# A change to a kernel

A Trainium2 kernel in Tile. Each change is traced through the code before it is run; then its result is given, and at the end why.

## The inputs

From the reference program:

~~~python
D_MODEL = 1024
BATCH = 1
SEQ = 256
DEPTH = 2
CHUNK = 64
Q_BLOCK = 128
RMS_EPS = 1e-6
D_FF = 2816
POOL_WINDOWS = (2, 4, 8, 16)
POOL_GROUP = D_MODEL // 8
POOL_WIDTH = POOL_GROUP * len(POOL_WINDOWS)
FOX_HEADS = 8
FOX_HEAD_DIM = D_MODEL // (2 * FOX_HEADS)
FOX_WIDTH = FOX_HEADS * FOX_HEAD_DIM
AB_IN = POOL_WIDTH + 3 * FOX_WIDTH + FOX_HEADS
AB_MIX = POOL_WIDTH + FOX_WIDTH
MLA_HEADS = 16
MLA_NOPE = 64
MLA_ROPE = 32
MLA_V = 64
MLA_Q_LORA = 256
MLA_KV_LORA = 128
MLA_IN = MLA_Q_LORA + MLA_KV_LORA + MLA_ROPE
ROPE_THETA = 10000.0
N_EVEN = (DEPTH + 1) // 2
N_ODD = DEPTH // 2
N_A_LAYERS = DEPTH // 2
N_B_LAYERS = DEPTH - N_A_LAYERS
EPS = 1e-6
NEG = -1e30
M_HEADS = 8
M_DV = D_MODEL // M_HEADS
M_DQK = M_DV // 2
M_CHUNK = 64
N_QH = 16
N_KVH = 4
HEAD_DIM = 64
CMP_BLOCK = 32
CMP_STRIDE = 16
CMP_HIDDEN = 256
SEL_BLOCK = 64
SEL_TOPK = 16
WINDOW = 512
Q_BLOCK_2 = 64
FORCE_SCORE = 1e4
_drawn_inputs = setup_inputs
def setup_inputs(seed=0):
    out = dict(first_inputs(seed))
    for name, value in second_inputs(seed + 1).items():
        if name != "x":
            out[name + "_2"] = value
    return out
def setup_inputs(seed=0):
    import zlib
    import numpy as np
    out = dict(_drawn_inputs(seed))
    spreads = {}
    factors = {'mla_q_norm': 6.131,
     'mla_kv_norm': 4.02,
     'ffn_norm_2': 3.245,
     'a_g_head_2': 5.45,
     'kv_norm_2': 8.0,
     'cmp_pe_2': 8.0,
     'k_norm_2': 8.0,
     'b_q_norm_2': 8.0}
    for name, (base, spread) in spreads.items():
        noise = np.random.default_rng([zlib.crc32(name.encode()), seed]).standard_normal(out[name].shape)
        drawn = base * np.exp(spread * noise) if base else spread * noise
        out[name] = __import__('jax').numpy.asarray(drawn.astype(out[name].dtype))
    for name, factor in factors.items():
        out[name] = (out[name] * factor).astype(out[name].dtype)
    return out
~~~

## The kernel

This version passes the check below. Parts that the changes do not touch are left out, as marked.

~~~python
from contextlib import ExitStack
import numpy as np
import concourse.bass as bass
import concourse.tile as tile
from concourse import mybir
from concourse._compat import with_exitstack
F32 = mybir.dt.float32
F32R = mybir.dt.float32r
BF = mybir.dt.bfloat16
I32 = mybir.dt.int32
AF = mybir.ActivationFunctionType
ALU = mybir.AluOpType
AX = mybir.AxisListType
PSUM = bass.MemoryType.PSUM
P = 128
# ... lines 16 to 21 left out
EPS = 1e-6
# ... lines 23 to 51 left out
class Unit:
    def __init__(self, hi, lo, k0, n):
        self.hi, self.lo, self.k0, self.n = hi, lo, k0, n
    def at(self, k, a, b):
        o = (k - self.k0) * self.n
        return self.hi[:, o + a:o + b], self.lo[:, o + a:o + b]
class K:
    def __init__(self, tc, ctx):
        self.tc, self.nc, self.ctx = tc, tc.nc, ctx
        e = ctx.enter_context
        self.cst = e(tc.tile_pool(name="cst", bufs=1))
        self.raw = e(tc.tile_pool(name="raw", bufs=NRAW))
        self.spl = e(tc.tile_pool(name="spl", bufs=NSPL))
        self.xt = e(tc.tile_pool(name="xt", bufs=2))
        self.tmp = e(tc.tile_pool(name="tmp", bufs=2))
        self.mm = e(tc.tile_pool(name="mm", bufs=6, space=PSUM))
        self.tr = e(tc.tile_pool(name="tr", bufs=2, space=PSUM))
        self.plan, self.made = [], []
        self.used = self.freed = 0
    def mat(self, w, c0, c1, k0, k1):
        n = c1 - c0
        if (k1 - k0) * n > UNIT:
            for k in range(k0, k1, UNIT // n):
                self.mat(w, c0, c1, k, k + UNIT // n)
            return
        src = w[k0 * P:k1 * P, c0:c1].rearrange("(c p) n -> p c n", p=P)
        self.plan.append(((k1 - k0) * n, k0, n, [(lambda r: r.rearrange("p (c n) -> p c n", n=n), src)], None))
    def pump(self, n=NSPL):
        nc = self.nc
        while len(self.made) < len(self.plan) and len(self.made) < self.freed + n:
            size, k0, n, srcs, cuts = self.plan[len(self.made)]
# ... lines 83 to 91 left out
            self.made.append(Unit(hi, lo, k0, n))
    def take(self):
        self.pump()
        self.used += 1
        return self.made[self.used - 1]
    def free(self, n=None):
        self.freed = self.used if n is None else self.freed + n
        self.pump()
    def mm3(self, out, x, w, start, stop):
        mm = self.nc.tensor.matmul
        (xh, xl), (wh, wl) = x, w
        mm(out, xh, wh, start=start, stop=False)
        mm(out, xh, wl, start=False, stop=False)
        mm(out, xl, wh, start=False, stop=stop)
    def ws3(self, out, w, x, start, stop):
        mm = self.nc.tensor.matmul
        (xh, xl), (wh, wl) = x, w
        mm(out, wh, xh, start=start, stop=False)
        mm(out, wh, xl, start=False, stop=False)
        mm(out, wl, xh, start=False, stop=stop)
    def pair(self):
        return self.xt.tile([P, 8, T], F32R, name="xh"), self.xt.tile([P, 8, T], F32R, name="xl")
    def bank(self):
        return self.mm.tile([P, 512], F32, name="bank")
# ... lines 116 to 124 stand in the diff
        for it in range(3):
            o = y if it < 2 else out
            if n == 1:
                v.tensor_scalar(a, y, y, u, op0=ALU.mult, op1=ALU.mult)
                v.tensor_scalar(o, a, -1.5, y, op0=ALU.add, op1=ALU.mult)
                continue
            v.tensor_mul(a, y, y)
            v.tensor_mul(a, a, u)
            v.tensor_scalar(a, a, -1.5, None, op0=ALU.add)
            v.tensor_mul(o, a, y)
    def split(self, hi, lo, src):
        self.nc.scalar.copy(hi, src)
        self.nc.vector.tensor_sub(lo, src, hi.bitcast(F32))
    def rms(self, rs, src, n, gain=None):
        nc = self.nc
        junk = self.tmp.tile([P, D], BF, name="junk", bufs=1)
        nc.scalar.activation(junk[:, :n], src, AF.Square, accum_out=rs)
        self.rsqrt(rs, rs, 1, 1.0 / n, EPS)
# ... lines 143 to 146 left out
    def turn(self, t, q):
        nc = self.nc
        xh, xl, _, gain, _ = self.nx
        o = slice(t * P, (t + 1) * P)
        c = slice(q * 4, q * 4 + 4)
        with self.first_up():
            ps = self.tbank().rearrange("p (c n) -> p c n", c=4)
            for i in range(4):
                nc.tensor.transpose(ps[:, i, :], self.H[:, t, (q * 4 + i) * P:(q * 4 + i + 1) * P], self.ident)
            xg = self.tmp.tile([P, 4, P], F32, name="xg")
            nc.vector.tensor_mul(xg, ps, gain[:, c].unsqueeze(2).to_broadcast([P, 4, P]))
            self.split(xh[:, c, o], xl[:, c, o], xg)
    def lead(self):
# ... lines 160 to 162 left out
        xh, xl = self.pair()
        rs = self.tmp.tile([P, 2], F32, name="rs")
        self.nx = (xh, xl, rs, *self.gains.pop(0))
    def scales(self, t):
        _, _, rs, _, final = self.nx
        r = rs[:, t:t + 1]
# ... lines 169 to 176 left out
        r1 = pool.tile([P, 2], F32, name="r1", bufs=2)
        self.rms(r1[:, 0:1], h, D)
        junk = self.tmp.tile([P, D], BF, name="junk", bufs=1)
        nc.scalar.activation(junk, g, AF.Square, scale=r1[:, 0:1], accum_out=r1[:, 1:2])
        self.rsqrt(r, r1[:, 1:2], 1, 1.0 / D, EPS)
        nc.vector.tensor_mul(r, r, r1[:, 0:1])
        nc.scalar.mul(h, g, r1[:, 0:1])
    def first(self, us, dots, then=None):
        n = len(us) // 4
        with self.in_order():
            for i, u in enumerate(us):
                dots(u, 0)
                if i in (n - 1, 2 * n - 1):
                    self.turn(1, (i + 1) // n - 1)
            self.scales(1)
            for i, u in enumerate(us):
                dots(u, 1)
# ... lines 194 to 203 stand in the diff
                for n in range(2):
                    add(0, n)
                    if not self.nx:
                        self.store(0, n)
            k = len(us) - 2
            for i, u in enumerate(us[:k]):
                for n in range(2):
                    dots(u, 1, n)
                if i < 2 and self.nx:
                    self.turn(0, i)
            if self.nx:
                self.scales(0)
            for n in range(2):
                for u in us[k:]:
                    dots(u, 1, n)
                with self.first_up():
                    add(1, n)
                if not self.nx:
                    self.store(1, n)
        self.free()
# ... lines 224 to 226 left out
    def rows(self, cols, out=None):
        nc = self.nc
        ps = self.tbank()[:, :T]
        for t in range(2):
            nc.tensor.transpose(ps[:, t * P:(t + 1) * P], cols[:, t:t + 1].to_broadcast([P, P]), self.ident)
        nc.scalar.copy(out, ps[:out.shape[0]])
    def plan_ffn(self, wg, wu, wd, extra={}):
        for j in range(5):
            for w in (wg, wu):
                self.mat(w, j * 512, j * 512 + 512, 0, 8)
            if j in extra:
                extra[j]()
        for q in range(4):
            srcs = [(lambda r, z=z: r.rearrange("p (c z n) -> p c z n", z=2, n=256)[:, :, z, :],
                     w[q * 256:(q + 1) * 256, 2560:].rearrange("(c p) n -> p c n", p=P))
                    for z, w in enumerate((wg, wu))]
            self.plan.append((UNIT, q * 2, 512, srcs, None))
        self.mat(wd, 0, D, 0, 22)
    def ffn(self, hooks=None):
        nc = self.nc
        xh, xl, rs = self.nx[:3]
        tk = [slice(0, P), slice(P, T)]
        with ExitStack() as ctx:
            hp = ctx.enter_context(self.tc.tile_pool(name="hT", bufs=1))
# ... lines 251 to 253 left out
            def flush():
                for _ in range(len(late)):
                    late.pop(0)()
            def act(j, t, g, u, w):
                s = self.tmp.tile([P, 512], F32, name="sil")
                nc.scalar.activation(s[:, :w], g, AF.Silu, scale=rs[:, t:t + 1])
                nc.vector.scalar_tensor_tensor(s[:, :w], u, rs[:, t:t + 1], s[:, :w], op0=ALU.mult, op1=ALU.mult)
                def turn():
                    n = w // P
                    pt = self.tbank().rearrange("p (c n) -> p c n", c=4)
                    for c in range(n):
                        nc.tensor.transpose(pt[:, c, :], s[:, c * P:(c + 1) * P], self.ident)
                    self.split(hh[:, j * 4:j * 4 + n, tk[t]], hl[:, j * 4:j * 4 + n, tk[t]], pt[:, :n, :])
                late.append(turn)
            def dots(ps, us, t):
                for u in us:
                    for k in range(u.k0, u.k0 + 2):
                        self.mm3(ps, (xh[:, k, tk[t]], xl[:, k, tk[t]]), u.at(k, 0, 512), k == 0, k == 7)
            us = [self.take() for _ in range(4)]
            ps = [[self.bank(), self.bank()] for _ in range(2)]
            self.first(us, lambda u, t: dots(ps[0][t], [u], t))
            for _ in range(4):
                u = self.take()
                for t in range(2):
                    dots(ps[1][t], [u], t)
                self.free()
# ... lines 280 to 283 left out
            for j in range(1, 6):
                pair = []
                for _ in range(2 if j < 5 else 1):
                    ps = [self.bank(), self.bank()]
                    pair.append(ps)
                    for q in range(4):
                        u = self.take()
                        for t in range(2):
                            dots(ps[t], [u], t)
                        flush()
                        self.free()
# ... lines 295 to 301 left out
            ys = [[self.bank(), self.bank()] for _ in range(2)]
            def down(u, t, n):
                k = u.k0
                self.mm3(ys[t][n], (hh[:, k, tk[t]], hl[:, k, tk[t]]), u.at(k, n * 512, n * 512 + 512), k == 0, k == 21)
            def add(t, n):
                h = self.H[:, t, n * 512:(n + 1) * 512]
                nc.vector.scalar_tensor_tensor(h, ys[t][n], 0.5, h, op0=ALU.mult, op1=ALU.add)
            for i in range(17):
                u = self.take()
                for t in range(2):
                    for n in range(2):
                        down(u, t, n)
                if i % 4 == 1:
                    flush()
                self.free()
# ... lines 317 to 323 stand in the diff
            k = u.k0
# ... lines 325 to 344 stand in the diff
        nc.vector.scalar_tensor_tensor(out, x, 0.0, a, op0=ALU.min, op1=ALU.subtract)
    def three(self, pool, src, sign):
        nc = self.nc
        out = pool.tile([P, T], BF, name="three")
        nc.vector.memset(out, 0.0)
        r = self.tmp.tile([P, 512], F32, name="sil")[:8].rearrange("p (a t) -> p a t", a=2)
        b = pool.tile([8, T], BF, name="threeb")
        nc.vector.tensor_scalar(r[:, 0], src, sign, None, op0=ALU.mult)
        nc.vector.tensor_copy(out[0:8], r[:, 0])
        nc.vector.tensor_sub(r[:, 1], r[:, 0], out[0:8])
# ... lines 355 to 358 left out
    def cumsum_rows(self, lf):
        nc = self.nc
        ps = self.tbank()
        tri2 = self.c[:, C_TRI:C_TRI + T]
        nc.tensor.matmul(ps[:8, :T], lf[:, 0, :], tri2, start=True, stop=False, skip_group_check=True)
        nc.tensor.matmul(ps[:8, P:T], lf[:, 1, :], tri2[:, :P], start=False, stop=True, skip_group_check=True)
        return ps[:8, :T]
    def attention(self, pool, heads, q, k, v, yh, yl, y0, mask, extra=None, scale=None, fill=None):
# ... lines 367 to 370 left out
        def logits(p):
            p0 = self.bank()[:, :T].rearrange("p (j s) -> p j s", j=2)
            p1 = self.bank().rearrange("p (j s) -> p j s", j=2)
# ... lines 374 to 381 left out
            m2 = mask.unsqueeze(1).to_broadcast([P, 2, P])
# ... lines 383 to 385 left out
        def soft(p):
            p0, p1 = S[p]
            st = pool.tile([P, 3, 4], F32, name="st", bufs=3)
            nc.vector.tensor_reduce(st[:, 0, 0:2], p0, axis=AX.X, op=ALU.max, negate=True)
            nc.vector.tensor_reduce(st[:, 0, 2:4], p1, axis=AX.X, op=ALU.max, negate=True)
            if scale is not None:
                for t in range(2):
                    nc.vector.tensor_scalar(st[:, 0, 2 * t:2 * t + 2], st[:, 0, 2 * t:2 * t + 2], scale[:, t:t + 1], None,
                                            op0=ALU.mult)
            sc = [1.0, 1.0] if scale is None else [scale[:, 0:1], scale[:, 1:2]]
            e0 = pool.tile([P, 2, P], F32, name="e0", bufs=2)
            e1 = pool.tile([P, 2, T], F32, name="e1", bufs=2)
            for j in range(2):
                nc.scalar.activation(e0[:, j], p0[:, j], AF.Exp, bias=st[:, 0, j:j + 1], scale=sc[0],
                                     accum_out=st[:, 1, j:j + 1])
                nc.scalar.activation(e1[:, j], p1[:, j], AF.Exp, bias=st[:, 0, 2 + j:3 + j], scale=sc[1],
                                     accum_out=st[:, 1, 2 + j:3 + j])
            nc.vector.reciprocal(st[:, 2], st[:, 1])
            nc.gpsimd.tensor_mul(e0, e0, st[:, 2, 0:2].unsqueeze(2).to_broadcast([P, 2, P]))
            nc.gpsimd.tensor_mul(e1, e1, st[:, 2, 2:4].unsqueeze(2).to_broadcast([P, 2, T]))
            S[p] = [e0, e1]
        def turn(p):
            e0, e1 = S[p]
            S[p] = []
            for j in range(2):
                pt = self.tbank()[:, :384]
                nc.tensor.transpose(pt[:, 0:P], e0[:, j], self.ident)
                nc.tensor.transpose(pt[:, P:T], e1[:, j, :P], self.ident)
                nc.tensor.transpose(pt[:, T:384], e1[:, j, P:], self.ident)
                et = pool.tile([P, 384], F32, name="et", bufs=3)
                (nc.vector.tensor_copy if j else nc.scalar.copy)(et, pt)
                S[p].append(et)
        def values(p):
            po = self.bank()[:, :T]
# ... lines 420 to 425 left out
            self.split(yh[:, y0 + p, :], yl[:, y0 + p, :], po)
        for s in range(pairs + 2):
# ... lines 428 to 435 left out
            if 0 <= s - 1 < pairs:
                turn(s - 1)
    def plan_fox(self, w, wp, wo):
        self.mat(w, 1536, 2056, 0, 8)
        for c in (512, 1024, 0):
            self.mat(w, c, c + 512, 0, 8)
# ... lines 442 to 444 left out
    def cols3(self, xh, xl, n, us=None, c0=0, free=True):
        us = us or [self.take() for _ in range(4)]
        for c in range(c0, c0 + n):
            ps = self.bank()[:, :T]
            for u in us:
                for k in range(u.k0, u.k0 + 2):
                    self.ws3(ps, u.at(k, c * P, c * P + P), (xh[:, k, :], xl[:, k, :]), k == 0, k == 7)
            yield c, ps
        if free:
            self.free()
    def fox(self, bias):
        nc = self.nc
        xh, xl, rs = self.nx[:3]
        with ExitStack() as ctx:
            pool = ctx.enter_context(self.tc.tile_pool(name="fox", bufs=1))
            v = pool.tile([P, 2, 512], F32, name="v")
            lf = pool.tile([P, 2, 8], F32, name="lf")
            pv = [[self.bank(), self.bank()] for _ in range(2)]
            def dots(u, t):
                k = u.k0
                for n in range(2):
# ... lines 466 to 475 stand in the diff
            qT = pool.tile([P, 4, T], F32, name="qT")
            kz = pool.tile([P, 8, T], F32, name="kz")
            nc.gpsimd.memset(kz, 0.0)
            for c, ps in self.cols3(xh, xl, 4):
                if c == 0:
                    self.rows(rs, rb)
                nc.vector.scalar_tensor_tensor(qT[:, c, :], ps, 0.125, rb, op0=ALU.mult, op1=ALU.mult)
            f3 = None
            for c, ps in self.cols3(xh, xl, 4):
                if c == 1:
                    f3 = self.three(pool, self.cumsum_rows(lf), -1.0)
# ... lines 487 to 489 left out
            yh, yl = self.pair()
# ... lines 491 to 495 left out
            nc.vector.reciprocal(inv, self.c[:, C_CNT:C_CNT + 16])
            us = [self.take() for _ in range(4)]
            def pool_in(g0):
                for g, ps in self.cols3(xh, xl, 2, us, g0, g0 == 2):
# ... lines 500 to 507 left out
                    df = self.tmp.tile([P, 512], F32, name="sil")[:, :T]
                    nc.vector.scalar_tensor_tensor(df, s[:, 16:], 1.0 / w, u[:, 16:], op0=ALU.mult, op1=ALU.subtract)
                    nc.vector.tensor_mul(df[:, :w], s[:, 16:16 + w], inv[:, :w])
                    nc.vector.tensor_sub(df[:, :w], df[:, :w], u[:, 16:16 + w])
                    self.split(yh[:, g, :], yl[:, g, :], df)
            def pooled():
                wp = self.take()
                for g in range(4):
                    ps = self.bank()[:, :T]
                    self.ws3(ps, wp.at(g, 0, P), (yh[:, g, :], yl[:, g, :]), True, True)
                    y = self.tmp.tile([P, 512], F32, name="sil")[:, :T]
                    nc.scalar.mul(y, ps, self.g[:, G_PS + g:G_PS + g + 1])
                    self.split(yh[:, g, :], yl[:, g, :], y)
                self.free()
            self.attention(
                pool, 8, lambda h, t: qT[:, h // 2, t * P:(t + 1) * P], lambda h: kz[:, h, :],
                lambda h, s: v[:, s, h * 64:h * 64 + 64], yh, yl, 4, self.mcb,
                extra=lambda h: (self.sel[:, h, :], f3), fill={0: lambda: pool_in(0), 1: lambda: pool_in(2), 3: pooled})
            self.mix_out(yh, yl)
    def plan_mla(self, w, wq, wkv, wo):
        self.mat(w, 0, 416, 0, 8)
# ... lines 529 to 540 left out
    def rope_tables(self, positions):
# ... lines 542 to 545 left out
        with self.tc.tile_pool(name="rope", bufs=1) as pool:
            pi = pool.tile([P, T], I32, name="pi")
            nc.sync.dma_start(pi, positions.to_broadcast([P, T]))
# ... lines 549 to 551 left out
            v.tensor_scalar(ang, ang, self.c[:, C_FRQ:C_FRQ + 1], None, op0=ALU.mult)
            v.tensor_scalar(n, ang, 1.0 / (2 * np.pi), 12582912.0, op0=ALU.mult, op1=ALU.add)
            v.tensor_scalar(n, n, -12582912.0, None, op0=ALU.add)
# ... lines 555 to 558 left out
            for c in (c1, c2, c3):
                v.scalar_tensor_tensor(ang, n, -c, ang, op0=ALU.mult, op1=ALU.add)
# ... lines 561 to 563 left out
            v.tensor_scalar(self.sin, self.sin, self.c[:, C_SGN:C_SGN + 1], None, op0=ALU.mult)
            v.tensor_scalar(ang, ang, float(np.pi / 2), None, op0=ALU.add)
            v.tensor_scalar(n, ang, float(np.pi), None, op0=ALU.is_gt)
            v.scalar_tensor_tensor(ang, n, -two_pi, ang, op0=ALU.mult, op1=ALU.add)
            v.tensor_scalar(ang, ang, lim, -lim, op0=ALU.min, op1=ALU.max)
            nc.scalar.activation(self.cos, ang, AF.Sin)
    def rope(self, out, ps, n):
        nc = self.nc
        sw = self.tmp.tile([P, 512], F32, name="sil")[:, :T]
# ... lines 573 to 576 left out
    def mla(self):
        nc = self.nc
        xh, xl, rs = self.nx[:3]
        with ExitStack() as ctx:
# ... lines 581 to 595 left out
            def latent_kv(t):
# ... lines 597 to 601 left out
                def turn():
                    pt = self.tbank()[:, :P]
                    nc.tensor.transpose(ptr[:32, o], cn[:, t, 384:], self.ident)
                    nc.tensor.transpose(pt, cn[:, t, 256:384], self.ident)
                    nc.scalar.mul(ch[:, 2, o], pt, gc[:, 2:3])
                    nc.vector.scalar_tensor_tensor(cl[:, 2, o], pt, gc[:, 2:3], ch[:, 2, o].bitcast(F32), op0=ALU.mult,
                                                   op1=ALU.subtract)
                return turn
            def latent_q(t):
                o = slice(t * P, (t + 1) * P)
                nc.vector.tensor_copy(cn[:, t, :256], pq[t])
                def turn():
                    pt = self.tbank()[:, :T].rearrange("p (c n) -> p c n", c=2)
                    for c in range(2):
                        nc.tensor.transpose(pt[:, c, :], cn[:, t, c * P:(c + 1) * P], self.ident)
                    for c in range(2):
                        nc.scalar.mul(ch[:, c, o], pt[:, c], gc[:, c:c + 1])
                        nc.vector.scalar_tensor_tensor(cl[:, c, o], pt[:, c], gc[:, c:c + 1], ch[:, c, o].bitcast(F32),
                                                       op0=ALU.mult, op1=ALU.subtract)
                return turn
            def proj(u, t, kv):
                ps, o, n = (pk[t], 256, 416) if kv else (pq[t], 0, 256)
                for k in range(u.k0, u.k0 + 2):
                    self.mm3(ps, (xh[:, k, t * P:(t + 1) * P], xl[:, k, t * P:(t + 1) * P]), u.at(k, o, n), k == 0, k == 7)
            us = [self.take() for _ in range(4)]
            with self.in_order():
                for u in us:
                    proj(u, 0, True)
                    if u.k0 == 2:
                        self.turn(1, 0)
                turns = [latent_kv(0)]
                proj(us[0], 0, False)
                self.turn(1, 1)
                self.scales(1)
                for u in us[1:3]:
                    proj(u, 0, False)
                with self.first_up():
                    for u in us:
                        proj(u, 1, True)
                    turns.append(latent_kv(1))
                proj(us[3], 0, False)
                with self.first_up():
                    turns.append(latent_q(0))
                for i, u in enumerate(us):
# ... lines 646 to 657 left out
            def queries(i):
                us = [self.take(), self.take()]
                def dots(a):
                    ps = self.bank()[:, :T]
                    for z, u in enumerate(us):
                        self.ws3(ps, u.at(z, a, a + P), (ch[:, z, :], cl[:, z, :]), z == 0, z == 1)
                    return ps
                for c in range(2):
                    ps = dots(512 + c * P)
                    qr = self.tmp.tile([P, 512], F32, name="sil")[:, :T]
# ... lines 668 to 671 left out
                    for z in range(2):
                        ps = dots((2 * c + z) * P)
# ... lines 674 to 676 left out
                self.free()
            def keys(i, then=None):
                u = self.take()
                nc.scalar.copy(kT[64:96, 8 * i:8 * i + 4, :], kr.unsqueeze(1).to_broadcast([32, 4, T]))
                nc.vector.tensor_copy(kT[64:96, 8 * i + 4:8 * i + 8, :], kr.unsqueeze(1).to_broadcast([32, 4, T]))
                for c in range(4):
                    ps = self.bank()[:, :T]
# ... lines 684 to 687 left out
                    if then and c == 1:
                        then()
                for t in range(2):
                    ps = self.bank()
# ... lines 692 to 694 left out
                self.free()
# ... lines 696 to 699 left out
            queries(0)
            for t in range(2):
                r = rq[:, t:t + 1]
                norm(r, cn[:, t, :256], t, 256)
                nc.vector.tensor_scalar(r, r, 96 ** -0.5, None, op0=ALU.mult)
            yh, yl = self.pair()
            self.attention(
                pool, 16, lambda h, t: qT[:, h, t * P:(t + 1) * P], lambda h: kT[:, h, :],
                lambda h, s: v[:, s, h * 64:h * 64 + 64], yh, yl, 0, self.mmb, scale=rq,
                fill={0: lambda: keys(1), 1: lambda: queries(1)})
            self.mix_out(yh, yl)
# ... lines 711 to 717 stand in the diff
            self.mm3(ps, (xh[:, k, t * P:(t + 1) * P], xl[:, k, t * P:(t + 1) * P]), u.at(k, n0, n1), k == 0, k == 7)
    def tok3(self, xh, xl, ps, us, n0, n1):
        for t in range(2):
            for u in us:
                self.dots2(xh, xl, ps[t], u, t, n0, n1)
    def mlstm(self, bias):
        nc = self.nc
        mm = nc.tensor.matmul
        xh, xl, rs = self.nx[:3]
        with ExitStack() as ctx:
            pool = ctx.enter_context(self.tc.tile_pool(name="mlstm", bufs=1))
            rb = pool.tile([P, T], F32, name="rb")
# ... lines 730 to 743 stand in the diff
                pf = self.tbank()
                mm(pf[:, 0:8], tri, lf[:, 0, :], start=True, stop=True, skip_group_check=True)
                mm(pf[:, 8:16], one, lf[:, 0, :], start=True, stop=False, skip_group_check=True)
                mm(pf[:, 8:16], tri, lf[:, 1, :], start=False, stop=True, skip_group_check=True)
                F = pool.tile([P, 2, 8], F32, name="F")
                nc.vector.tensor_copy(F.rearrange("p a b -> p (a b)"), pf[:, :16])
                a = pool.tile([P, 2, 8], F32, name="a")
                nc.vector.tensor_sub(a, li, F)
                pa = self.tbank()
                for t in range(2):
                    nc.tensor.transpose(pa[:8, t * P:(t + 1) * P], a[:, t, :], self.ident)
# ... lines 755 to 762 left out
                em = pool.tile([P, 2, 8], F32, name="em")
                emf = em.rearrange("p a b -> p (a b)")
                nc.vector.tensor_add(emf, pm[:, :16], F.rearrange("p a b -> p (a b)"))
                nc.scalar.activation(emf, emf, AF.Exp, scale=-1.0)
                return a, m3, em
# ... lines 768 to 770 left out
            for c, ps in self.cols3(xh, xl, 4):
                if c == 0:
                    self.rows(rs, rb)
                if c == 2:
                    a, m3, em = decay()
                for j in range(2):
                    o = slice(64 * j, 64 * j + 64)
                    nc.vector.scalar_tensor_tensor(qz[o, 2 * c + j, :], ps[o], 0.125, rb[o], op0=ALU.mult, op1=ALU.mult)
            for c, ps in self.cols3(xh, xl, 4):
# ... lines 780 to 782 left out
            for n in range(2):
                ps = [self.bank(), self.bank()]
                for _ in range(4):
                    u = self.take()
                    self.tok3(xh, xl, ps, [u], 0, 512)
                    self.free()
                for t in range(2):
                    nc.scalar.mul(v1[:, t, n * 4:n * 4 + 4, :128], ps[t].rearrange("p (h d) -> p h d", h=4), rs[:, t:t + 1])
            y = pool.tile([P, 2, D], F32, name="y")
            yh, yl = self.pair()
            mt2 = self.mtb.unsqueeze(1).to_broadcast([P, 2, P])
            S = {}
            def weigh(h):
                pe = self.bank()[:, :384]
                mm(pe[:, :T], self.sel[:, h, :], m3, start=True, stop=False, skip_group_check=True)
                mm(pe[:, T:], self.sel[:, h, :], m3[:, P:], start=False, stop=False, skip_group_check=True)
                for o in (0, T):
                    mm(pe[:, o:o + P], self.identb, self.mtb, start=False, stop=True, skip_group_check=True)
                pq = self.bank()[:, :384]
                c = h // 2
                mm(pq[:, :T], kT[:, c, :P], qz[:, h, :], start=True, stop=True, skip_group_check=True)
                mm(pq[:, T:], kT[:, c, P:], qz[:, h, P:], start=True, stop=True, skip_group_check=True)
                w = pool.tile([P, 384], F32, name="w", bufs=3)
                nc.scalar.activation(w[:, :T], pe[:, :T], AF.Exp, bias=a[:, 0, h:h + 1])
                nc.scalar.activation(w[:, T:], pe[:, T:], AF.Exp, bias=a[:, 1, h:h + 1])
                nc.vector.tensor_mul(w, w, pq)
                S[h] = w
            def apply(h, pn, i):
                w = S.pop(h)
                o = slice(i * 129, i * 129 + 129)
# ... lines 813 to 835 stand in the diff
                for t in range(2):
                    o = slice(t * P, (t + 1) * P)
                    ps = self.tbank().rearrange("p (c n) -> p c n", c=4)[:, :n]
                    for i in range(n):
                        nc.tensor.transpose(ps[:, i, :], y[:, t, (h0 + i) * P:(h0 + i + 1) * P], self.ident)
# ... lines 841 to 869 stand in the diff
    def kv(self, ctx, w2):
        nc = self.nc
        per = self.ctx.enter_context(self.tc.tile_pool(name="per", bufs=1))
        self.kT = per.tile([P, 2, 2, T], F32, name="kTs")
        self.vv = per.tile([P, 2, 2, T], F32, name="vvs")
        self.kc = per.tile([P, 4, 32], F32, name="kcs")
        self.vc = per.tile([P, 4, 64], F32, name="vcs")
        self.kq = per.tile([P, 3], F32, name="kq")
        nc.vector.tensor_scalar(self.kq, self.g[:, G_KN:G_KN + 3], self.g[:, G_QN:G_QN + 1], 0.125, op0=ALU.mult, op1=ALU.mult)
        nc.gpsimd.memset(self.kc, 0.0)
        cp = self.cp = ctx.enter_context(self.tc.tile_pool(name="cmp", bufs=1))
# ... lines 881 to 884 left out
        xh, xl, rs = self.nx[:3]
        with ExitStack() as inner:
            pool = inner.enter_context(self.tc.tile_pool(name="kv", bufs=1))
            kns = []
            def branch(b, ps):
                for t in range(2):
                    nc.scalar.mul(self.vv[:, t, b, :], ps[t][:, T:], rs[:, t:t + 1])
                    kn = pool.tile([P, 4, 64], F32, name="kn", bufs=4)
                    self.head_norm(kn, ps[t][:, :T].rearrange("p (h d) -> p h d", d=64), rs[:, t:t + 1], 4)
                    kns.append((b, t, kn))
            def turn():
                b, t, kn = kns.pop(0)
                pt = self.tbank()[:, :T].rearrange("p (c n) -> p c n", c=2)
                for c in range(2):
                    nc.tensor.transpose(pt[:, c, :], kn[:, 2 * c:2 * c + 2, :].rearrange("p h d -> p (h d)"), self.ident)
                nc.vector.tensor_scalar(self.kT[:, :, b, t * P:(t + 1) * P], pt, self.kq[:, 1 + b:2 + b], None, op0=ALU.mult)
            ps = [self.bank(), self.bank()]
            self.first([self.take() for _ in range(4)], lambda u, t: self.dots2(xh, xl, ps[t], u, t, 0, 512))
            branch(0, ps)
            ps = [self.bank(), self.bank()]
            for _ in range(4):
                u = self.take()
                self.tok3(xh, xl, ps, [u], 0, 512)
                self.free()
            branch(1, ps)
            self.lead()
            for q in range(2):
                self.turn(0, q)
            self.scales(0)
            rb = pool.tile([P, T], F32, name="rb")
            self.rows(rs, rb)
            for c, ps in self.cols3(xh, xl, 4):
# ... lines 917 to 921 left out
                if c > 0:
                    turn()
            turn()
    def plan_cmp(self, w1):
        self.mat(w1, 0, 256, 0, 16)
    def cmp_build(self, b):
# ... lines 928 to 932 left out
        for i in range(2):
            src = self.tk[:, b, :, 16 * i:16 * i + 240].rearrange("p h (c j s) -> p j h c s", j=8, s=2)[..., 0]
            pe = self.pe[:, b * 16 + 8 * i:b * 16 + 8 * i + 8]
            ex = self.tmp.tile([P, 512], F32, name="sil").rearrange("p (j h c) -> p j h c", h=4, c=16)[:, :, :, :15]
            nc.vector.tensor_add(ex, src, pe.unsqueeze(2).unsqueeze(3).to_broadcast([P, 8, 4, 15]))
            self.split(*[e[:, 8 * i:8 * i + 8, :, :15] for e in self.ex], ex)
    def cmp_prod(self, b, late):
        nc = self.nc
        ps = self.bank()[:, :T]
        for q in range(4):
            u = self.take()
            for j in range(q * 4, q * 4 + 4):
                self.mm3(ps, [e[:, j].rearrange("p h c -> p (h c)") for e in self.ex], u.at(j, 0, T), j == 0, j == 15)
            self.free()
# ... lines 947 to 949 left out
    def cmp_turn(self, b, hid, late):
# ... lines 951 to 954 left out
        if b == 0:
# ... lines 956 to 961 left out
            self.head_norm(kn, pk.unsqueeze(1), None, 1)
            def keys():
# ... lines 964 to 966 left out
                nc.vector.tensor_scalar(self.kc[:64, :, :15], kv4, self.kq[:64, 0:1], None, op0=ALU.mult)
                nc.vector.tensor_scalar(self.kc[64:, :, 16:31], kv4, self.kq[:64, 0:1], None, op0=ALU.mult)
            late.append(keys)
            return
        hr = self.tk.rearrange("p a h n -> p (a h n)")[:, :1024].rearrange("p (c h n) -> p c h n", c=2, h=4)
        for c in range(2):
            nc.vector.tensor_copy(
                hr[:, c].rearrange("p h (g s) -> p h g s", g=4),
# ... lines 975 to 983 left out
    def head_norm(self, out, ps, rs, n):
        nc = self.nc
        sq = self.tmp.tile([P, 4, P], F32, name="xg").rearrange("p a b -> p (a b)")[:, :n * 64]
        sq = sq.rearrange("p (h d) -> p h d", d=64)
        r = self.tmp.tile([P, n], F32, name=f"hrr{n}")
        nc.scalar.activation(sq, ps, AF.Square, scale=1.0 if rs is None else rs)
        nc.vector.tensor_reduce(r, sq, axis=AX.X, op=ALU.add)
# ... lines 991 to 998 left out
    def nsa(self):
        nc = self.nc
        mm = nc.tensor.matmul
        xh, xl, rs = self.nx[:3]
        with ExitStack() as ctx:
# ... lines 1004 to 1019 left out
            def evac(parts, t, h0):
                raw = self.tmp.tile([P, 512], F32, name="sil")
                sq = self.tmp.tile([P, 4, P], F32, name="xg").rearrange("p a b -> p (a b)")
# ... lines 1023 to 1030 left out
            def turn(raw, t, c0):
                pt = self.tbank().rearrange("p (c n) -> p c n", c=4)
                for c in range(4):
                    nc.tensor.transpose(pt[:, c, :], raw[:, c * P:(c + 1) * P], self.ident)
                nc.vector.tensor_copy(qT[:, c0:c0 + 4, t * P:(t + 1) * P], pt)
# ... lines 1036 to 1085 left out
            yh, yl = self.pair()
# ... lines 1087 to 1099 left out
            def soft(p):
                st = pool.tile([P, 3, 3, 4], F32, name="st", bufs=2)
                es = []
                for i, x in enumerate(S[p]):
# ... lines 1104 to 1114 left out
                    for b in range(m):
                        h = 2 * p + (b // 2 if i == 0 else i - 1)
                        nc.scalar.activation(e[:, b], x3[:, b], AF.Exp, bias=st[:, 0, i, b:b + 1],
                                             scale=rq[:, min(i, 1), h:h + 1],
# ... lines 1119 to 1127 left out
            def turn(p):
                e0, *e1 = S[p]
                S[p] = []
                for j in range(2):
                    et = pool.tile([P, 2, 384], F32, name="et", bufs=3)
                    for b in range(2):
                        pt = self.tbank()[:, :384]
                        nc.tensor.transpose(pt[:, :P], e0[:, 2 * j + b], self.ident)
                        nc.tensor.transpose(pt[:, P:T], e1[j][:, b, :P], self.ident)
                        nc.tensor.transpose(pt[:, T:], e1[j][:, b, P:], self.ident)
                        (nc.scalar.copy if b else nc.vector.tensor_copy)(et[:, b], pt)
                    S[p].append(et)
# ... lines 1140 to 1181 left out
    ps = k.tbank()[:, :8]
# ... lines 1183 to 1306 left out
~~~

## The check

Each version is built for the chip and then run in the instruction-level simulator with its race detector on. The run must end, and the outputs must be finite and agree with the reference within bounds. A version can fail by a data race, a semaphore race, a deadlock, NaN or inf, wrong values, a read of memory that it has not written, or a refusal by the build. The simulator fills memory that was never written with NaN and refuses most reads of bytes that still belong to an earlier tile. Tile gives a tile its slot at its first write; tiles of one tag take their slots in the order in which the code first writes them, while other ready work may be reordered; a deadlock over slots is found when the kernel is built. The race detector takes semaphore waits and drains, with what follows from them, as order. Queue order serves between TensorE's matmuls and transposes, except in the row-tile case below; on another engine it does not order a compute instruction's write after an earlier compute instruction's read, whatever the distance. It also counts as data races, when nothing orders them, two engines on one PSUM bank and 32-partition quadrant, reads included; two matmuls from different row tiles of one tiling mode into one bank and quadrant; and two Pool instructions in which different Q7 cores both read or both write the same 16 partitions, the cores being counted from each operand's start partition. A wait on an engine's compute instruction covers its earlier compute instructions. Most reads of SBUF or PSUM bytes last written under another tensor's name are refused, padding included.

## Change 1, to the kernel above

~~~diff
--- before.py
+++ after.py
@@ -116,9 +116,8 @@
     def tbank(self):
         return self.tr.tile([P, 512], F32, name="tbank")
     def rsqrt(self, out, x, n, scale=1.0, eps=0.0):
-        u = self.tmp.tile([P, n], F32, name=f"rsu{n}")
-        a = self.tmp.tile([P, n], F32, name=f"rsa{n}")
-        y = self.tmp.tile([P, n], F32, name=f"rsy{n}")
+        shape = [P, *n] if isinstance(n, tuple) else [P, n]
+        u, a, y = (self.tmp.tile(shape, F32, name=f"rs{c}{'x'.join(map(str, shape[1:]))}") for c in "uay")
         v = self.nc.gpsimd
         v.tensor_scalar(u, x, 0.5 * scale, 0.5 * eps, op0=ALU.mult, op1=ALU.add)
         v.tensor_scalar(y.bitcast(I32), u.bitcast(I32), -0.5, float(0x5ef759df - 2 ** 31), op0=ALU.mult, op1=ALU.add)
@@ -194,10 +193,12 @@
                 self.free(1)
                 if then and i == n:
                     then()
-    def tail(self, us, dots, add):
+    def tail(self, us, dots, add, then={}):
         self.lead()
         with self.in_order():
             for u in us:
+                if u.k0 in then:
+                    then[u.k0]()
                 for n in range(2):
                     dots(u, 0, n)
             with self.first_up():
@@ -317,7 +318,7 @@
             self.tail([self.take() for _ in range(5)], down, add)
     def plan_out(self, w):
         self.mat(w, 0, D, 0, 8)
-    def mix_out(self, yh, yl, then=None):
+    def mix_out(self, yh, yl, then={}):
         nc = self.nc
         ys = [[self.bank(), self.bank()] for _ in range(2)]
         def dots(u, t, n):
@@ -325,20 +326,20 @@
             self.mm3(ys[t][n], (yh[:, k, t * P:(t + 1) * P], yl[:, k, t * P:(t + 1) * P]),
                      u.at(k, n * 512, n * 512 + 512), k == 0, k == 7)
         for k in range(4):
+            if k in then:
+                then[k]()
             u = self.take()
             for t in range(2):
                 for n in range(2):
                     dots(u, t, n)
             self.free()
-        if then:
-            then()
         def add(t, n):
             h = self.H[:, t, n * 512:(n + 1) * 512]
             nc.vector.tensor_add(h, ys[t][n], h)
-        self.tail([self.take() for _ in range(4)], dots, add)
-    def log_sigmoid(self, out, x, n):
-        nc = self.nc
-        a = self.tmp.tile([P, n], F32, name=f"lsa{n}")
+        self.tail([self.take() for _ in range(4)], dots, add, then)
+    def log_sigmoid(self, out, x):
+        nc = self.nc
+        a = self.tmp.tile([P, 2, 8], F32, name="lsa")
         nc.vector.scalar_tensor_tensor(a, x, -1.0, x, op0=ALU.mult, op1=ALU.min)
         nc.scalar.activation(a, a, AF.Exp)
         nc.scalar.activation(a, a, AF.Ln, bias=1.0)
@@ -466,10 +467,11 @@
                     self.mm3(pv[t][n][:, :260], (xh[:, k, t * P:(t + 1) * P], xl[:, k, t * P:(t + 1) * P]),
                              u.at(k, n * 260, n * 260 + 260), k == 0, k == 7)
             self.first([self.take() for _ in range(8)], dots)
+            f = pool.tile([P, 2, 8], F32, name="f")
             for t in range(2):
-                f = pool.tile([P, 8], F32, name="f", bufs=2)
-                nc.vector.scalar_tensor_tensor(f, pv[t][1][:, 252:260], rs[:, t:t + 1], bias, op0=ALU.mult, op1=ALU.add)
-                self.log_sigmoid(lf[:, t, :], f, 8)
+                nc.vector.scalar_tensor_tensor(f[:, t, :], pv[t][1][:, 252:260], rs[:, t:t + 1], bias, op0=ALU.mult, op1=ALU.add)
+            self.log_sigmoid(lf, f)
+            for t in range(2):
                 nc.scalar.mul(v[:, t, :260], pv[t][0][:, :260], rs[:, t:t + 1])
                 nc.scalar.mul(v[:, t, 260:], pv[t][1][:, :252], rs[:, t:t + 1])
             rb = pool.tile([P, T], F32, name="rb")
@@ -711,7 +713,9 @@
     def plan_mlstm(self, w, wo):
         for c in (2048, 0, 512, 1024, 1536):
             self.mat(w, c, c + 512, 0, 8)
-        self.mat(w, 2560, 3088, 0, 8)
+        for c in (2560, 2824):
+            for k in (0, 3, 6):
+                self.mat(w, c, c + 264, k, min(k + 3, 8))
         self.plan_out(wo)
     def dots2(self, xh, xl, ps, u, t, n0, n1):
         for k in range(u.k0, min(u.k0 + UNIT // u.n, 8)):
@@ -730,14 +734,20 @@
             sg = pool.tile([P, 2, D], F32, name="sg")
             lf = pool.tile([P, 2, 8], F32, name="lf")
             li = pool.tile([P, 2, 8], F32, name="li")
+            hs = pool.tile([P, 2], F32, name="hs")
+            f = pool.tile([P, 2, 16], F32, name="f")
+            def gate(t, c, ps):
+                o = sg[:, t, c:c + ps.shape[-1]]
+                nc.scalar.activation(o, ps, AF.Tanh, scale=hs[:, t:t + 1])
+                nc.gpsimd.tensor_scalar(o, o, 0.5, 0.5, op0=ALU.mult, op1=ALU.add)
             ps = [self.bank(), self.bank()]
             self.first([self.take() for _ in range(4)], lambda u, t: self.dots2(xh, xl, ps[t], u, t, 0, 512))
+            nc.gpsimd.tensor_scalar(hs, rs, 0.5, None, op0=ALU.mult)
             for t in range(2):
-                f = pool.tile([P, 16], F32, name="f", bufs=2)
-                nc.vector.scalar_tensor_tensor(f, ps[t][:, :16], rs[:, t:t + 1], bias, op0=ALU.mult, op1=ALU.add)
-                nc.vector.tensor_copy(li[:, t, :], f[:, :8])
-                self.log_sigmoid(lf[:, t, :], f[:, 8:], 8)
-                nc.scalar.activation(sg[:, t, :496], ps[t][:, 16:], AF.Sigmoid, scale=rs[:, t:t + 1])
+                nc.vector.scalar_tensor_tensor(f[:, t, :], ps[t][:, :16], rs[:, t:t + 1], bias, op0=ALU.mult, op1=ALU.add)
+                gate(t, 0, ps[t][:, 16:])
+            nc.vector.tensor_copy(li, f[:, :, :8])
+            self.log_sigmoid(lf, f[:, :, 8:])
             def decay():
                 tri = self.c[:, C_TRI:C_TRI + P]
                 one = self.c[:, C_ONE:C_ONE + P]
@@ -813,23 +823,25 @@
                 mm(pn[0][:, o], w[:, :P], v1[:, 0, h, :], start=True, stop=True, skip_group_check=True)
                 mm(pn[1][:, o], w[:, P:T], v1[:, 0, h, :], start=True, stop=False, skip_group_check=True)
                 mm(pn[1][:, o], w[:, T:], v1[:, 1, h, :], start=False, stop=True, skip_group_check=True)
-            def finish(t, pn, h0, n):
-                num = pn.rearrange("p (h d) -> p h d", d=129)[:, :n, :128]
-                den = pn.rearrange("p (h d) -> p h d", d=129)[:, :n, 128]
-                r = pool.tile([P, 4, 3], F32, name="hr", bufs=2)
-                nc.vector.scalar_tensor_tensor(r[:, 0, :n], den, -1.0, em[:, t, h0:h0 + n], op0=ALU.mult, op1=ALU.max)
-                nc.vector.tensor_tensor(r[:, 0, :n], den, r[:, 0, :n], op=ALU.max)
-                nc.vector.reciprocal(r[:, 1, :n], r[:, 0, :n])
-                sq = pool.tile([P, 3, P], F32, name="sq", bufs=2)
-                nc.scalar.activation(sq[:, :n], num, AF.Square)
-                nc.vector.tensor_reduce(r[:, 2, :n], sq[:, :n], axis=AX.X, op=ALU.add)
-                nc.vector.tensor_mul(r[:, 3, :n], r[:, 1, :n], r[:, 1, :n])
-                nc.vector.tensor_mul(r[:, 2, :n], r[:, 2, :n], r[:, 3, :n])
-                self.rsqrt(r[:, 2, :n], r[:, 2, :n], n, 1.0 / P, EPS)
-                nc.vector.tensor_mul(r[:, 1, :n], r[:, 1, :n], r[:, 2, :n])
-                yv = y[:, t, h0 * P:(h0 + n) * P].rearrange("p (h d) -> p h d", d=P)
-                nc.vector.tensor_mul(yv, num, r[:, 1, :n].unsqueeze(2).to_broadcast([P, n, P]))
-                nc.gpsimd.tensor_mul(yv, yv, sg[:, t, h0 * P:(h0 + n) * P].rearrange("p (h d) -> p h d", d=P))
+            def finish(pn, h0, n):
+                r = pool.tile([P, 4, 2, 3], F32, name="hr", bufs=2)[:, :, :, :n]
+                num = [x.rearrange("p (h d) -> p h d", d=129)[:, :n, :128] for x in pn]
+                for t in range(2):
+                    den = pn[t].rearrange("p (h d) -> p h d", d=129)[:, :n, 128]
+                    nc.vector.scalar_tensor_tensor(r[:, 0, t], den, -1.0, em[:, t, h0:h0 + n], op0=ALU.mult, op1=ALU.max)
+                    nc.vector.tensor_tensor(r[:, 0, t], den, r[:, 0, t], op=ALU.max)
+                    sq = pool.tile([P, 3, P], F32, name="sq", bufs=2)
+                    nc.scalar.activation(sq[:, :n], num[t], AF.Square)
+                    nc.vector.tensor_reduce(r[:, 2, t], sq[:, :n], axis=AX.X, op=ALU.add)
+                nc.vector.reciprocal(r[:, 1], r[:, 0])
+                nc.gpsimd.tensor_mul(r[:, 3], r[:, 1], r[:, 1])
+                nc.gpsimd.tensor_mul(r[:, 2], r[:, 2], r[:, 3])
+                self.rsqrt(r[:, 2], r[:, 2], (2, n), 1.0 / P, EPS)
+                nc.gpsimd.tensor_mul(r[:, 1], r[:, 1], r[:, 2])
+                for t in range(2):
+                    yv = y[:, t, h0 * P:(h0 + n) * P].rearrange("p (h d) -> p h d", d=P)
+                    nc.vector.tensor_mul(yv, num[t], r[:, 1, t].unsqueeze(2).to_broadcast([P, n, P]))
+                    nc.gpsimd.tensor_mul(yv, yv, sg[:, t, h0 * P:(h0 + n) * P].rearrange("p (h d) -> p h d", d=P))
             gh = self.g[:, G_HEAD:G_HEAD + 8]
             def turn(h0, n):
                 c = slice(h0, h0 + n)
@@ -841,29 +853,28 @@
                     xg = self.tmp.tile([P, 4, P], F32, name="xg")[:, :n]
                     nc.vector.tensor_mul(xg, ps, gh[:, c].unsqueeze(2).to_broadcast([P, n, P]))
                     self.split(yh[:, c, o], yl[:, c, o], xg)
+            groups = ((0, 3), (3, 3), (6, 2))
             weigh(0)
             weigh(1)
-            ps = [[self.bank()[:, :264], self.bank()[:, :264]] for _ in range(2)]
-            for _ in range(8):
-                u = self.take()
-                for n in range(2):
-                    self.tok3(xh, xl, ps[n], [u], n * 264, n * 264 + 264)
-                self.free()
-            for n in range(2):
-                for t in range(2):
-                    nc.scalar.activation(sg[:, t, 496 + n * 264:760 + n * 264], ps[n][t], AF.Sigmoid, scale=rs[:, t:t + 1])
-            groups = ((0, 3), (3, 3), (6, 2))
-            for g, (h0, n) in enumerate(groups):
-                pn = [self.bank()[:, :387] for _ in range(2)]
-                for i in range(n):
-                    if h0 + i + 2 < 8:
-                        weigh(h0 + i + 2)
-                    apply(h0 + i, pn, i)
-                for t in range(2):
-                    finish(t, pn[t], h0, n)
-                if g > 0:
-                    turn(*groups[g - 1])
-            self.mix_out(yh, yl, lambda: turn(*groups[2]))
+            for h in range(8):
+                if h in (0, 3):
+                    ps = [self.bank()[:, :264] for _ in range(2)]
+                if h < 6:
+                    self.tok3(xh, xl, ps, [self.take()], 0, 264)
+                    self.free()
+                    weigh(h + 2)
+                if h in (2, 5):
+                    for t in range(2):
+                        gate(t, 496 if h == 2 else 760, ps[t])
+                g = h // 3
+                h0, n = groups[g]
+                if h == h0:
+                    pn = [self.bank()[:, :387] for _ in range(2)]
+                apply(h, pn, h - h0)
+                if h == h0 + n - 1:
+                    finish(pn, h0, n)
+            turn(*groups[0])
+            self.mix_out(yh, yl, {3: lambda: turn(*groups[1]), 6: lambda: turn(*groups[2])})
     def plan_kv(self, w):
         for c in (512, 1024, 0):
             self.mat(w, c, c + 512, 0, 8)
~~~

### Trace

1. Hunks in order.
 - `rsqrt`: `n` may be a tuple; the tiles `rsu`, `rsa`, `rsy` take their names from the joined shape.
 - `tail` and `mix_out`: `then` becomes a dict keyed by chunk; calls are made before chunk k.
 - `log_sigmoid`: fixed `[P, 2, 8]` scratch `lsa`, no width argument.
 - `fox`: one `f` tile for both halves.
 - `plan_mlstm`: the last 528 columns become two 264-wide column sets, each in three k-units.
 - `mlstm`: new `hs` and `f`; `gate` replaces Sigmoid by Tanh plus an affine on Pool.
 - `finish`: takes both token halves at once, `hr` is `[P, 4, 2, 3]`, some multiplies move to Pool.
 - Main loop: projection, `weigh`, `apply` and `finish` are interleaved over h = 0..7; `turn` calls move.

2. `rsqrt`. With n = 1 the shape is [P, 1] and the name is `rsu1`, as before; the branch `n == 1` still holds. With (2, 3) the shape is [P, 2, 3], the name is `rsu2x3`, and the tuple fails `n == 1`, so the `tensor_mul` path runs. The operand `r[:, 2]` of the sliced `hr` is [P, 2, n], equal in shape to the tile. Does the result keep its sign? `y` starts negative through the `- 2 ** 31` constant, each `o = a * y` with `a` near -1 flips it, and three trips end positive. The iteration lines are not altered. All operands are in SBUF, which Pool may access.

3. `log_sigmoid` and its callers. `a` is [P, 2, 8]. In `fox`, x is `f` and out is `lf`, both [P, 2, 8]; both `f[:, t, :]` are written before the call. In `mlstm`, x is `f[:, :, 8:]` of a [P, 2, 16] tile, hence [P, 2, 8]. `li` takes `f[:, :, :8]`. Both halves are written by the loop above. Both printed call sites use the new signature.

4. Weight units. What is UNIT? `dots` for 512-wide units walks two chunks, and D-wide units walk one, so UNIT is 1024. A 264-wide unit of three chunks holds 792, at most 1024, so `mat` does not recurse. The ranges are 0..3, 3..6 and 6..8. `dots2` walks `min(u.k0 + 1024 // 264, 8)`, that is k0+3: chunks 0-2, 3-5, 6-7. `start` is at k = 0 and `stop` at k = 7. That gives six units, and `if h < 6` takes six, with `free` after each. Plan order is c = 2560 (h 0-2) and then 2824 (h 3-5); `plan_out` follows. No take is missing or extra. The staging body of `pump` is left out, but it already handles sizes below UNIT, such as 416 × 2 = 832.

5. Gate values and columns. The Tanh has scale `hs` = 0.5·rs, then `0.5 * t + 0.5`, which is the sigmoid of rs·z. `hs` is written after `self.first`, which contains `self.scales(1)`, so both columns of rs are final in code order. Columns: 0..496 from `ps[t][:, 16:]`, 496..760 at h = 2, 760..1024 at h = 5. Are they written before `finish` reads? Group 0 reads 0..384. Group 1 reads 384..768 at h = 5, needing the last gate for 760..768; that gate stands above `finish` in the same trip. Group 2 reads 768..1024 at h = 7. All covered. In `gate`, Pool touches only `sg`, not PSUM; the Tanh evacuation is on ScalarE.

6. PSUM slots of `bank`, six in all. `weigh(0)` and `weigh(1)` take four and release them once w is made. h = 0: ps takes two, `weigh(2)` two, pn two. Live across the trip are ps and pn, which leaves two slots for each `weigh`. h = 1 writes ps again, then `weigh(3)`. h = 2: `weigh(4)`, then the gate drains ps. h = 3: the new ps pair is first written; the drained pair leaves room for it. `weigh(5)` follows, then the new pn, which may wait for `finish` of group 0. Does that `finish` need anything later? It reads pn, `em` and `r`, and its last PSUM read is `tensor_mul(yv, num[t], ...)`; nothing in it hangs on later matmuls. h = 6: third pn, after ps is drained at h = 5. Then ys takes four, with at most pn's two still live. No cycle.

7. `w` has three buffers. At h = 0, heads 0, 1 and 2 are live; at h = 1, `weigh(3)` waits for `apply(0)`, which precedes it. At h = 5, `weigh(7)` waits on `apply(4)`. It closes likewise.

8. Accumulation bits. Each ps half owns a bank, and only k = 0 clears it; the matmuls interleaved between units go to other banks. Within pn[1], the second matmul of a head accumulates immediately after its start and before the next head's start. By the Trainium skill's PSUM page a start clears the bits of the whole bank but not the data, so finished columns survive.

9. `finish` operands. `den` and `num[t]` are PSUM, and each Vector instruction has just one PSUM tensor: `(den, em)`, `(den, r)`, `(num, r broadcast)`. The Pool multiplies read only `r`, `yv` and `sg`, all SBUF. `r[:, 0, t]` and `r[:, 2, t]` are written for both t before `reciprocal` and the Pool chain; `r[:, 1]` and `r[:, 3]` are written before they are read. For n = 2 the slice `:n` keeps the third column out of every read. All operands start at partition 0, so the Pool cores keep their own partitions. Cross-engine order comes from tile dependencies.

10. `then`. In `mix_out`, k = 0..2 read yh chunks 0-2, written by `turn(*groups[0])`. Key 3 fires before chunk 3 and writes chunks 3-5. The tail units have k0 = 4, 5, 6, 7; key 6 fires before chunk 6 and writes 6-7, both token halves. The t = 1 pass comes after. Can the call inside `in_order()` jam? Its transposes need y of group 2, from the Vector and Pool work of h = 7, which does not wait for the tail. It uses two `tbank` and two `xg` slots, each consumed within the call. The earlier `self.lead()` changes `self.nx`, which this local `turn` does not read. The body of `in_order` is left out. The `mix_out` call in `nsa` is also left out; a non-dict third argument there would break `k in then`, and nothing printed shows one.

11. Space. `hr` grows from 96 to 192 bytes, `lsa` by 64 and `hs` is small; the other scratch names replace old ones. Growth is a few hundred bytes at most, and the total cannot be formed.

12. Weighing. Counts, columns, slot order and operand placement agree throughout. The riskiest new access is group 1's read of `sg` columns 760..768 at h = 5, closed by `gate(t, 496 if h == 2 else 760, ps[t])` standing before `finish(pn, h0, n)`. The next is the late `turn` inside `tail`, closed by `if u.k0 in then` ahead of `dots(u, 0, n)`. The forecast is a pass; the remaining doubt lies in the unseen `in_order` and space lines.

Verdict before the run: it passes the check (chance of passing: 84 in 100).

### Result

The version passed the check.

## Why change 1 passed

A near version read memory that it had not written, or went out of bounds:

~~~text
RuntimeError: Attempt to read data for sbuf tensor xh_11966 (id: 2346) accessed memory that's potentially conflicting with
  - xh_9416 (line 113, id: 1525)
~~~

From that version to this one:

~~~diff
--- before.py
+++ after.py
@@ -194,8 +194,10 @@
                 if then and i == n:
                     then()
-    def tail(self, us, dots, add):
+    def tail(self, us, dots, add, then={}):
         self.lead()
         with self.in_order():
             for u in us:
+                if u.k0 in then:
+                    then[u.k0]()
                 for n in range(2):
                     dots(u, 0, n)
@@ -324,6 +326,5 @@
             self.mm3(ys[t][n], (yh[:, k, t * P:(t + 1) * P], yl[:, k, t * P:(t + 1) * P]),
                      u.at(k, n * 512, n * 512 + 512), k == 0, k == 7)
-        m = max(4, *then) if then else 4
-        for k in range(m):
+        for k in range(4):
             if k in then:
                 then[k]()
@@ -333,10 +334,8 @@
                     dots(u, t, n)
             self.free()
-        if m in then:
-            then[m]()
         def add(t, n):
             h = self.H[:, t, n * 512:(n + 1) * 512]
             nc.vector.tensor_add(h, ys[t][n], h)
-        self.tail([self.take() for _ in range(8 - m)], dots, add)
+        self.tail([self.take() for _ in range(4)], dots, add, then)
     def log_sigmoid(self, out, x):
         nc = self.nc
~~~

The easiest place to break is the supply of the next layer's operand. `self.lead()` in `tail` takes a new `xh`/`xl` pair. Its t = 0 half is written by `self.turn(0, i)`, run only for `i < 2` inside `for i, u in enumerate(us[:k])`, with `k = len(us) - 2`. So a tail that prepares a next layer needs at least four units.

This version keeps `self.tail([self.take() for _ in range(4)], dots, add, then)`: k = 2, both turns run and all eight chunks of the t = 0 half are written. The late `turn(*groups[2])` runs in the tail's first pass, through `if u.k0 in then`, before chunk 6.

The near version instead moved that call out of `tail`. Its listed differences leave the keys 3 and 6 unchanged, so `m = max(4, *then)` is 6 and the tail takes `8 - m` = 2 units. Then k = 0, the loop is empty and `self.turn(0, i)` never runs. The next layer reads `xh_11966` where the bytes still bear `xh_9416`, an older pair in a reused slot, and the run refuses it. The message names the two tiles; the missing turns come from the code, and the exact reading matmul is likely in `first`'s t = 0 pass.

On a chip. No chip run of this version is shown, and a pass in the simulator leaves that open.

The trace in hindsight. The forecast was right. Step 10 decided it: the tail's units are chunks 4 to 7, and keys 3 and 6 fire before the chunks they fill. It did not count `len(us) - 2` = 2 or tie it to `self.turn(0, i)`, the requirement that the near version broke; of `self.lead()` it asked only whether the local `turn` reads `self.nx`. Recounted, the units (3 × 264 = 792), gate columns (496, 760, 1024), six banks, three `w` buffers and `hr` bytes (96 to 192) hold. The pass settles for the simulator the doubts over the left-out body of `in_order` in step 10, the unseen `mix_out` call in `nsa`, `pump`'s left-out staging in step 4 and the unformed space total in step 11.

To carry over. When a change alters how many units go to a shared tail, count the trips of every loop sized by `len(us)`, and check that the side work in them, here the two `self.turn(0, i)` calls that write the next operand, still all runs.
